# Multi-layer transformer forward pass with cross-attention and streamed mixture of experts

A Trainium2 kernel in Tile, and a series of changes to it. Each change is traced through the code, then its result is given.

The kernel runs a transformer forward pass over 256 tokens; its middle part is a mixture of 32 experts, taken in 16 units of one or two experts, with expert 0 handled beside them. Outside `overflow`, expert weights arrive in chunks of [128, 2, 512] through `load`, and `raws`, read by `nextraw` or, at `OVER`, by `takewhile`, names the pool and tag whose slot each chunk takes: `wraw`, `moeraw`, `mp`, `gbp` and some tags of `big`. For each chunk of a unit, except the first four, which are split beforehand, `stream` either multiplies the raw tile directly, when `NATIVE` and the unit bounds select it, or splits it into `high` on ScalarE and `low` on VectorE; TensorE accumulates the products in PSUM. Delayed work such as gathers, scatters and copies is queued with `at` and written out by `tick`, one tick per chunk. Tile orders the engines by tile accesses and slot releases, and `keep` holds the marked instructions in program order.

## The inputs

The reference program's inputs, by name, type and shape:

~~~text
x: float32 [1, 256, 1024]
mem: float32 [1, 256, 1024]
g_mem: float32 [1024]
rel_bias: float32 [32, 8]
g_mix: float32 [1, 1024]
w_in: float32 [1, 1024, 5136]
w_alpha_up: float32 [1, 16, 256]
b_alpha: float32 [1, 256]
g_gla_head: float32 [1, 4, 128]
w_proj_gla: float32 [1, 512, 1024]
w_proj_moba: float32 [1, 512, 1024]
w_out: float32 [1, 1024, 1024]
g_cross: float32 [1, 1024]
w_cq: float32 [1, 1024, 512]
w_ckv: float32 [1, 1024, 1024]
w_co: float32 [1, 512, 1024]
g_moe: float32 [1, 1024]
w_router_group: float32 [1, 1024, 4]
b_router_group: float32 [1, 4]
w_router_expert: float32 [1, 1024, 32]
b_router_expert: float32 [1, 32]
w_exp_gate: float32 [1, 32, 1024, 512]
w_exp_up: float32 [1, 32, 1024, 512]
w_exp_down: float32 [1, 32, 512, 1024]
g_final: float32 [1024]
norm_attn_2: float32 [2, 1024]
w_in_2: float32 [2, 1024, 5120]
b_gate_2: float32 [2, 2048]
diff_lambda_2: float32 [2, 4, 64]
diff_subln_2: float32 [2, 128]
w_o_diff_2: float32 [2, 512, 1024]
w_o_sb_2: float32 [2, 512, 1024]
w_out_2: float32 [2, 1024, 1024]
norm_ffn_2: float32 [2, 1024]
w_ffn_in_2: float32 [2, 1024, 5632]
w_ffn_out_2: float32 [2, 2816, 1024]
norm_final_2: float32 [1024]
~~~

## The kernel

This version passes the check below. Parts that the changes do not touch are left out, as marked.

~~~python
import collections
import functools
import itertools
import math
from contextlib import ExitStack
import numpy as np
import concourse.bass as bass
import concourse.tile as tile
from concourse import mybir
from concourse._compat import with_exitstack
F32 = mybir.dt.float32
F32R = mybir.dt.float32r
I32 = mybir.dt.int32
AF = mybir.ActivationFunctionType
ALU = mybir.AluOpType
AX = mybir.AxisListType
P = 128
T = 256
NT = T // P
D = 1024
KD = D // P
KC = 2
RAW = 4
MOE_RAW = 15
LAG = 3
PAST = 12
E0_DOWN = 44
E0_FIRST = 3
OVER = 11
GAINS = 8
NATIVE = (3, 8, 13)
NATIVE_FROM = 3
NATIVE_TO = 12
NATIVE_END = ()
EPS = 1e-6
NEG = -1e30
BUCKET_FROM = [16, 19, 21, 24, 27, 31, 35, 40, 46, 52, 59, 67, 77, 87, 99, 113]
def _bucket(d):
    return d if d < 16 else 16 + sum(d >= b for b in BUCKET_FROM) - 1
def make_consts():
    i = np.arange(P)
    s, c = i[:, None], i[None, :]
    f = np.float32
    cols = {}
    cols["ident"] = (s == c).astype(f)
    cols["tri16"] = ((s <= c) & (s // 64 == c // 64)).astype(f) / f(16.0)
    cols["nlincl"] = -(s >= c).astype(f)
    cols["nones"] = -np.ones((P, P), f)
    cols["ones"] = np.ones((P, P), f)
    cols["before"] = (s < c).astype(f)
    cols["kltq"] = (s < c).astype(f)
    cneg = np.where(c <= s, 0.0, NEG).astype(f)
    cols["cneg"] = np.concatenate([np.zeros((P, P), f), cneg, cneg], 1)
    e, r = np.arange(64)[None, :] // 32, np.arange(64)[None, :] % 32
# ... lines 55 to 60 left out
    for j in range(384):
        if j <= 255:
            oh[_bucket(255 - j), j] = 1.0
        else:
            oh[32, j] = NEG
    cols["bucket"] = oh
# ... lines 67 to 79 left out
GROUPS = (("ident", "ones", "before", "comb", "slots", "index", "down_from", "order"), ("tri16", "bucket"),
          ("cos", "sin", "cneg", "kltq", "nlincl", "nones"))
CONSTS, WHERE = make_consts()
@with_exitstack
def forward(ctx: ExitStack, tc: tile.TileContext, a: dict, out: bass.AP, dbg=None, upto=99):
    nc = tc.nc
    mm = nc.tensor.matmul
    const = ctx.enter_context(tc.tile_pool(name="const", bufs=1))
    big = ctx.enter_context(tc.tile_pool(name="big", bufs=1))
    wraw = ctx.enter_context(tc.tile_pool(name="wraw", bufs=RAW))
    whi = ctx.enter_context(tc.tile_pool(name="whi", bufs=4))
    wlo = ctx.enter_context(tc.tile_pool(name="wlo", bufs=4))
    tmp = ctx.enter_context(tc.tile_pool(name="tmp", bufs=2))
    gbp = ctx.enter_context(tc.tile_pool(name="gbp", bufs=1))
    sml = ctx.enter_context(tc.tile_pool(name="sml", bufs=3))
    psm = ctx.enter_context(tc.tile_pool(name="psm", bufs=4, space=bass.MemoryType.PSUM))
    pst = ctx.enter_context(tc.tile_pool(name="pst", bufs=2, space=bass.MemoryType.PSUM))
    psa = ctx.enter_context(tc.tile_pool(name="psa", bufs=2, space=bass.MemoryType.PSUM))
    dram = ctx.enter_context(tc.tile_pool(name="dram", bufs=1, space=bass.MemoryType.DRAM))
    def new(pool, shape, dt=F32, name="t", **kw):
        return pool.tile(shape, dt, name=name, tag=name, **kw)
    def bcast_rows(ap, n=P):
        return bass.AP(tensor=ap.tensor, offset=ap.offset, ap=[[0, n]] + [list(x) for x in ap.ap])
    x = new(big, [P, NT, D], name="x")
    ctab = {}
    def constants(pool, names, eng):
        first, end = WHERE[names[0]][0], sum(WHERE[names[-1]])
        v = new(pool, [P, end - first], name="c_" + names[0])
        eng.dma_start(out=v, in_=a["consts"][:, first:end])
        for k in names:
            ctab[k] = v[:, WHERE[k][0] - first:sum(WHERE[k]) - first]
# ... lines 111 to 117 left out
    def rstd_of(ss, n, dim, name):
        v = new(sml, [P, 8], name="v_" + name)
        nc.vector.tensor_scalar(v[:, :n], ss, 1.0 / dim, EPS, op0=ALU.mult, op1=ALU.add)
        r = new(sml, [P, 8], name="r_" + name)
        nc.gpsimd.tensor_tensor(r[:, :n], v[:, :n], mhalf[:, :n], op=ALU.pow)
        return r
    def gain(ap, pool=gbp, eng=nc.sync):
        g = new(pool, [P, D], name="gain")
        eng.dma_start(out=g, in_=bcast_rows(ap))
        return g
    def split(pool, shape, name):
        return new(pool, shape, F32R, name=name + "h"), new(pool, shape, F32R, name=name + "l")
    def free(ins):
        return ins
    def transpose_split(src, hi, lo, t, nk, scale=None, order=free):
        ps = new(pst, [P, 4, P], name="tp")
        for k in range(nk):
            order(nc.tensor.transpose(ps[:, k, :], src[:, k * P:(k + 1) * P], ident))
        h, l = hi[:, :, t * P:(t + 1) * P], lo[:, :, t * P:(t + 1) * P]
        if scale is None:
            order(nc.scalar.activation(h, ps[:, :nk], AF.Copy))
            order(nc.vector.tensor_sub(l, ps[:, :nk], h.bitcast(F32)))
        else:
            nc.scalar.activation(h, ps[:, :nk], AF.Copy, scale=scale)
            nc.vector.scalar_tensor_tensor(l, ps[:, :nk], scale, h.bitcast(F32), op0=ALU.mult, op1=ALU.subtract)
    def new_h(pool=big, pre="h"):
        return [split(pool, [P, 4, T], pre + n) for n in "AB"]
    def slices(*halves):
        return [(h[0][:, k], h[1][:, k]) for h in halves for k in range(h[0].shape[1])]
    class Norm:
        def __init__(self, g, pool=big, pre="h"):
            self.g, self.h = g, new_h(pool, pre)
            self.ss = new(sml, [P, 2, NT], name="ss" + pre)
        def feed(self, src, t, half, order=free):
            hs = slice(half * 512, half * 512 + 512)
            xg = new(tmp, [P, 512], name="xg")
            order(nc.vector.tensor_mul(xg, src, self.g[:, hs]))
            transpose_split(xg, *self.h[half], t, 4, order=order)
            sq = new(tmp, [P, 512], name="sq", bufs=1)
            order(nc.scalar.activation(sq, src, AF.Square, accum_out=self.ss[:, half, t:t + 1]))
        def done(self):
            s2 = new(sml, [P, NT], name="s2")
            nc.vector.tensor_add(s2, self.ss[:, 0], self.ss[:, 1])
            self.r = rstd_of(s2, NT, D, "n")
            self.xs = slices(*self.h)
            return self
        def scale(self, t):
            return self.r[:, t:t + 1]
    def norm_rows(src, g, out):
        ss = new(sml, [P, 1], name="ss")
        nc.scalar.activation(out, src, AF.Square, accum_out=ss)
        r = rstd_of(ss, 1, D, "n")
        nc.vector.scalar_tensor_tensor(out, src, r[:, 0:1], g, op0=ALU.mult, op1=ALU.mult)
    def scaled(dst, src, r, eng):
        if eng == "s":
            nc.scalar.activation(dst, src, AF.Copy, scale=r)
        else:
            nc.vector.tensor_scalar(dst, src, r, None, op0=ALU.mult)
    def keep(ins):
        return tc.keep_in_program_order(ins)
    def chunk(pool, tag, kc, n, dt=F32):
        v = new(pool, [P, KC, 512], dt, name=tag, **({"bufs": 2} if tag == "Y" else {}))
        return v if n == 512 else v.rearrange("p k n -> p (k n)")[:, 0:kc * n].rearrange("p (k n) -> p k n", n=n)
    def load(parts, kc, n, pool=wraw, tag="raw"):
        raw = chunk(pool, tag, kc, n)
        at = 0
        for src in parts:
            w = src.shape[1]
            nc.sync.dma_start(out=raw[:, :kc, at:at + w], in_=src.rearrange("(k p) n -> p k n", p=P))
            at += w
        return raw
    def high(raw, kc, n, order=free):
        h = chunk(whi, "wh", kc, n, F32R)
        order(nc.scalar.activation(h[:, :kc], raw[:, :kc], AF.Copy))
        return h
    def low(raw, h, kc, n, order=free):
        l = chunk(wlo, "wl", kc, n, F32R)
        order(nc.vector.tensor_sub(l[:, :kc], raw[:, :kc], h[:, :kc].bitcast(F32)))
        return l
    def halves(raw, kc, n, *order):
        h = high(raw, kc, n, *order)
        return h, low(raw, h, kc, n, *order)
    def wload(parts, kc, n):
        return halves(load(parts, kc, n), kc, n)
    def dense(xs, parts, n, evac, tail=1):
        nk = len(xs)
        ps = [new(psm, [P, 512], name="mm") for _ in range(NT)]
        step = KC if n == 512 else nk
        chunks = [(k0, min(step, nk - k0)) for k0 in range(0, nk, step)]
        def go(t, k0, kc, wh, wl):
            for i, (part, ww) in enumerate(((0, wh), (1, wh), (0, wl))):
                for k in range(kc):
                    mm(ps[t][:, :n], xs[k0 + k][part][:, t * P:(t + 1) * P], ww[:, k, :n],
                       start=(k0 == 0 and i == 0 and k == 0), stop=(k0 + kc == nk and i == 2 and k == kc - 1))
        held = []
        for c, (k0, kc) in enumerate(chunks):
            ww = wload([p[k0 * P:(k0 + kc) * P, :] for p in parts], kc, n)
            if c < len(chunks) - tail:
                for t in range(NT):
                    go(t, k0, kc, *ww)
            else:
                held.append((k0, kc, *ww))
        for t in range(NT):
            for c in held:
                go(t, *c)
            evac(t, ps[t])
    def add_to_x(xs, W, then=None):
        for half in range(2):
            hs = slice(half * 512, (half + 1) * 512)
            def evac(t, ps):
                nc.vector.tensor_add(x[:, t, hs], x[:, t, hs], ps)
                if then:
                    then(x[:, t, hs], t, half)
            dense(xs, [W[:, hs]], 512, evac, tail=3 if half else 1)
    def dump(name, ap):
        if dbg is not None and name in dbg:
            nc.sync.dma_start(out=dbg[name], in_=ap)
    gmix = gain(a["g_mix"][0], eng=nc.gpsimd)
    nc.scalar.preload_act_table_set("natural_log_exp_and_others")
    n1 = Norm(gmix)
    for t in range(NT):
        for half in range(2):
            n1.feed(x[:, t, half * 512:half * 512 + 512], t, half)
    n1.done()
    w_in = a["w_in"][0]
    mix = ExitStack()
    mp = mix.enter_context(tc.tile_pool(name="mixp", bufs=1))
    constants(mp, GROUPS[1][:1], nc.gpsimd)
# ... lines 246 to 251 left out
    for i, (part, ww) in enumerate(((0, wah), (1, wah), (0, wa_l))):
        for k in range(KD):
            mm(pt[:, 0:T], ww[:, k], n1.xs[k][part], start=(i == 0 and k == 0), stop=(i == 2 and k == KD - 1))
    alT = new(mp, [16, T], name="alT")
    nc.vector.tensor_copy(alT, pt[0:16, 0:T])
    pl = new(psa, [P, NT, 256], name="at")
    la = new(mp, [P, NT, 256], name="la")
    for t in range(NT):
        mm(pl[:, t], alT[:, t * P:(t + 1) * P], wal, start=True, stop=True)
        nc.vector.scalar_tensor_tensor(la[:, t], pl[:, t], n1.scale(t), bal, op0=ALU.mult, op1=ALU.add)
    az = new(mp, [P, 512], name="th", bufs=2).rearrange("p (t n) -> p t n", t=NT)
    nc.scalar.activation(az, la, AF.Abs)
# ... lines 264 to 283 left out
    qe, ke, qi, kd = [v.rearrange("p (j n) c -> p j (n c)", j=2) for v in (eqp, d1, bT, d2)]
    def evac(t, pp):
        qk = new(tmp, [P, 512], name="rows")
        scaled(qk, pp, n1.scale(t), "s")
        ps = new(pst, [P, 4, P], name="tp")
        for k in range(4):
            nc.tensor.transpose(ps[:, k, :], qk[:, k * P:(k + 1) * P], ident)
        ts = slice(t * P, (t + 1) * P)
        nc.vector.scalar_tensor_tensor(qe[:, :, ts], ps[:, 0:2], 0.125, qe[:, :, ts], op0=ALU.mult, op1=ALU.mult)
        nc.vector.tensor_mul(ke[:, :, ts], ke[:, :, ts], ps[:, 2:4])
        nc.vector.scalar_tensor_tensor(qi[:, :, ts], ps[:, 0:2], 0.125, qi[:, :, ts], op0=ALU.mult, op1=ALU.mult)
        nc.vector.tensor_mul(kd[:, :, ts], kd[:, :, ts], ps[:, 2:4])
    dense(n1.xs, [w_in[:, 0:512]], 512, evac)
    constants(mp, GROUPS[1][1:], nc.sync)
    constants(const, GROUPS[0][1:], nc.sync)
# ... lines 299 to 305 left out
    bdram = dram.tile([8, 384], F32, name="bdram")
    nc.gpsimd.dma_start(out=bdram, in_=brow)
    rdram = dram.tile([P, 8 * 384], F32, name="rdram")
# ... lines 309 to 334 left out
    def rows_into(dst, nrm):
        return lambda t, ps: scaled(dst[:, t], ps, nrm.scale(t), "sv"[t])
# ... lines 337 to 357 left out
    def rows_T(dst, nrm, scale=1.0):
        def evac(t, pp):
            qm = new(tmp, [P, 512], name="rows")
            scaled(qm, pp, nrm.scale(t), "vs"[t])
            ps = new(pst, [P, 4, P], name="tp")
            for k in range(4):
                nc.tensor.transpose(ps[:, k, :], qm[:, k * P:(k + 1) * P], ident)
            nc.scalar.activation(dst[:, :, t * P:(t + 1) * P], ps, AF.Copy, scale=scale)
        return evac
# ... lines 367 to 396 left out
    def softmax_scores(h, ps, qT, kT, rows, j):
        mm(ps[:, 0:256], qT[rows, j, P:2 * P], kT[rows, j, 0:256], start=True, stop=True)
        mm(ps[:, 256:384], qT[rows, j, 0:P], kT[rows, j, 0:P], start=True, stop=True)
# ... lines 400 to 410 left out
    def transpose_probs(p, pool):
        ps = new(pst, [P, 512], name="tp")
        for b in range(3):
            nc.tensor.transpose(ps[:, b * P:(b + 1) * P], p[:, b * P:(b + 1) * P], ident)
        pT = new(pool, [P, 3, P], name="pT", bufs=2)
        nc.any.tensor_copy(pT, ps[:, 0:384].rearrange("p (b q) -> p b q", b=3))
        return pT
# ... lines 418 to 440 left out
    def gates(nrm, zg, W, base, bias=None):
        for i in range(4):
            def evac(t, ps):
                dst = zg[:, i // 2, t, (i % 2) * 512:(i % 2) * 512 + 512]
                if bias is None:
                    scaled(dst, ps, nrm.scale(t), "s")
                else:
                    nc.vector.scalar_tensor_tensor(dst, ps, nrm.scale(t), bias[:, i * 512:(i + 1) * 512], op0=ALU.mult, op1=ALU.add)
            dense(nrm.xs, [W[:, base + 512 * i:base + 512 * (i + 1)]], 512, evac)
    def gate_tanh(zg):
        for i in range(2):
            nc.scalar.activation(zg[:, i], zg[:, i], AF.Tanh, scale=0.5)
    def merge(pool, zg, o1, o2, names, W1, W2, Wout, then):
        for half in range(2):
            hs = slice(half * 512, (half + 1) * 512)
            def evac(t, ps):
                nc.vector.scalar_tensor_tensor(zg[:, 0, t, hs], zg[:, 0, t, hs], 1.0, ps, op0=ALU.add, op1=ALU.mult)
            dense(slices(o1), [W1[:, hs]], 512, evac)
        halves = []
        for half in range(2):
            hs = slice(half * 512, (half + 1) * 512)
            m = split(pool, [P, 4, T], names[half])
            halves.append(m)
            def evac(t, ps):
                nc.vector.scalar_tensor_tensor(zg[:, 1, t, hs], zg[:, 1, t, hs], 1.0, ps, op0=ALU.add, op1=ALU.mult)
                nc.vector.tensor_add(zg[:, 0, t, hs], zg[:, 0, t, hs], zg[:, 1, t, hs])
                transpose_split(zg[:, 0, t, hs], *m, t, 4, scale=0.5)
# ... lines 468 to 484 left out
    rowp = rawstack.enter_context(tc.tile_pool(name="rowp", bufs=1, reuse_waits="tile"))
    moeraw = rawstack.enter_context(tc.tile_pool(name="moeraw", bufs=MOE_RAW, reuse_waits="tile"))
    def finish():
        for t in range(NT):
            nc.sync.dma_start(out=out[0, t * P:(t + 1) * P, :], in_=x[:, t])
    if upto <= 1:
        return finish()
    with tc.tile_pool(name="crossp", bufs=1, reuse_waits="tile") as cp:
# ... lines 493 to 496 left out
        for h in range(4):
            ps = new(psm, [P, NT, T], name="mm")
            for t in range(NT):
                mm(ps[:, t], qTc[:, h, t * P:(t + 1) * P], kTc[:, h], start=True, stop=True)
            nm = new(sml, [P, NT], name="nm")
            nc.vector.tensor_reduce(nm, ps, axis=AX.X, op=ALU.max, negate=True)
# ... lines 503 to 511 left out
        for h in range(4):
            p = pm[h]
            pt = new(pst, [P, NT, T], name="tp")
            for b in range(2):
                for t in range(NT):
                    nc.tensor.transpose(pt[:, b, t * P:(t + 1) * P], p[:, t, b * P:(b + 1) * P], ident)
            pT = new(cp, [P, NT, T], name="pTc", bufs=2)
            nc.any.tensor_copy(pT, pt)
            po = new(psa, [P, 512], name="at")
            for b in range(2):
                mm(po[:, 0:T], vc[:, b, h * P:(h + 1) * P], pT[:, b], start=(b == 0), stop=(b == 1))
            nc.scalar.activation(oT[0][:, h], po[:, 0:T], AF.Copy)
            nc.vector.tensor_sub(oT[1][:, h], po[:, 0:T], oT[0][:, h].bitcast(F32))
        gmoe = gain(a["g_moe"][0])
        xgm = new(cp, [P, NT, D], name="xgm")
        ssm = new(sml, [P, 2, NT], name="ssm")
        hTf = [new(big, [P, 4, T], F32R, name=n).bitcast(F32) for n in ("hAh", "hBh")]
        pl = []
        def logits(t, half):
            for k in range(4 * half, 4 * half + 4):
                keep(mm(pl[t][:, 0:36], hTf[half][:, k % 4, t * P:(t + 1) * P], wr[:, k], start=(k == 0), stop=(k == KD - 1)))
        def feed_moe(src, t, half):
            hs = slice(half * 512, half * 512 + 512)
            if half and t == 0:
                pl.extend(new(psm, [P, 512], name="mm") for _ in range(NT))
                for i in range(NT):
                    logits(i, 0)
            nc.vector.tensor_mul(xgm[:, t, hs], src, gmoe[:, hs])
            ps = new(pst, [P, 4, P], name="tp")
            for k in range(4):
                keep(nc.tensor.transpose(ps[:, k, :], xgm[:, t, half * 512 + k * P:half * 512 + (k + 1) * P], ident))
            sq = new(tmp, [P, 512], name="sq", bufs=1)
            nc.scalar.activation(sq, src, AF.Square, accum_out=ssm[:, half, t:t + 1])
            nc.scalar.copy(hTf[half][:, :, t * P:(t + 1) * P], ps)
            if half and t:
                logits(0, 1)
        xr = new(rowp, [P, NT, D], name="xr")
        wr = new(rowp, [P, KD, 36], name="wr")
        nc.gpsimd.dma_start(out=wr[:, :, 0:4], in_=a["w_router_group"][0].rearrange("(k p) n -> p k n", p=P))
# ... lines 551 to 553 left out
        nc.gpsimd.dma_start(out=rb[:, 4:36], in_=bcast_rows(a["b_router_expert"][0]))
        add_to_x(slices(oT), a["w_co"][0], feed_moe)
        ss = new(sml, [P, NT], name="s2")
        nc.vector.tensor_add(ss, ssm[:, 0], ssm[:, 1])
        rm = rstd_of(ss, NT, D, "m")
        logits(1, 1)
        lg = new(rowp, [P, NT, 36], name="lg")
        for t in range(NT):
            nc.vector.scalar_tensor_tensor(lg[:, t], pl[t][:, 0:36], rm[:, t:t + 1], rb, op0=ALU.mult, op1=ALU.add)
        for t in range(NT):
            keep(nc.scalar.activation(xr[:, t], xgm[:, t], AF.Copy, scale=rm[:, t:t + 1]))
    if upto <= 2:
        return finish()
    moe = ExitStack()
    mp = moe.enter_context(tc.tile_pool(name="moep", bufs=1, reuse_waits="tile"))
    mp2 = moe.enter_context(tc.tile_pool(name="moep2", bufs=1, reuse_waits="tile"))
    shared = [(big, "hAl"), (big, "hAh"), (big, "hBh")] + [(wraw, "raw")] * RAW
    free = [(moeraw, "raw")] * MOE_RAW + [(big, n) for n in ("kTc", "vc", "hBl")] + [(gbp, "gain")]
    raws = itertools.chain(shared[3:] + free + shared[:1], [(mp, "Y")] * 2, shared[3:] + free + shared[:1], itertools.cycle(shared[3:] + free + shared[:3]))
    closing = []
    def nextraw():
        return next(v for v in raws if not closing or v[0] is not big or v[1] in ("kTc", "vc"))
    wg, wu, wd = a["w_exp_gate"][0], a["w_exp_up"][0], a["w_exp_down"][0]
    def product(lhs, W, nk):
        acc = [new(psa, [P, 512], name="at") for _ in range(NT)]
        for k0 in range(0, nk, KC):
            raw = load([W[k0 * P:(k0 + KC) * P, :]], KC, 512, *nextraw())
            for t in range(NT):
                for k in range(KC):
                    keep(mm(acc[t], lhs(k0 + k, t), raw[:, k], start=(k0 + k == 0), stop=(k0 + k == nk - 1)))
                yield
        return acc
    e0 = []
    def expert0():
        def rows(k, t):
            return hTf[k // 4][:, k % 4, t * P:(t + 1) * P]
        acc = yield from product(rows, wg[0], KD)
        yield
        h0 = new(mp, [P, NT, 512], name="Y", bufs=2)
        for t in range(NT):
            keep(nc.scalar.activation(h0[:, t], acc[t], AF.Sigmoid, scale=rm[:, t:t + 1]))
            keep(nc.vector.scalar_tensor_tensor(h0[:, t], acc[t], rm[:, t:t + 1], h0[:, t], op0=ALU.mult, op1=ALU.mult))
        acc = yield from product(rows, wu[0], KD)
# ... lines 597 to 601 left out
        for t in range(NT):
            ps = new(pst, [P, 4, P], name="tp")
            for k in range(4):
                keep(nc.tensor.transpose(ps[:, k, :], h0[:, t, k * P:(k + 1) * P], ident))
            keep(nc.scalar.copy(hT0[:, :, t * P:(t + 1) * P], ps))
        e0.append(hT0)
    def expert0_down():
        hT0 = e0[0]
        for half in range(2):
            hs = slice(half * 512, (half + 1) * 512)
            acc = yield from product(lambda k, t: hT0[:, k, t * P:(t + 1) * P], wd[0, :, hs], 4)
            for t in range(NT):
                keep(nc.vector.scalar_tensor_tensor(x[:, t, hs], acc[t], wt[:, t, 0:1], x[:, t, hs], op0=ALU.mult, op1=ALU.add))
    side = expert0()
    for _ in range(E0_FIRST):
        next(side)
    def s3(name, n):
        return new(mp, [P, NT, n], name=name)
    def b3(v, n):
        return v.to_broadcast([P, NT, n])
# ... lines 622 to 625 left out
    def each(v):
        return v.rearrange("p t (g o) -> p t g o", o=1).to_broadcast([P, NT, 4, 8])
    def by_group(v):
        return v.rearrange("p t (g e) -> p t g e", g=4)
    tt, stt = nc.vector.tensor_tensor, nc.vector.scalar_tensor_tensor
    order, down_from = cst("order"), cst("down_from")
    def first_max(v, n, name, op=ALU.is_equal):
        m, at, mi, oh = s3("m" + name, 1), s3("at" + name, n), s3("mi" + name, 1), s3("oh" + name, n)
        nc.vector.tensor_reduce(m, v, axis=AX.X, op=ALU.max)
        for t in range(NT):
            stt(at[:, t], v[:, t], m[:, t], down_from[:, 0:n], op0=ALU.is_equal, op1=ALU.mult)
        nc.vector.tensor_reduce(mi, at, axis=AX.X, op=ALU.max)
        keep(tt(oh, at, b3(mi, n), op=op))
        return m, oh
    gm, others = first_max(lg[:, :, 0:4], 4, "g", ALU.not_equal)
    em = s3("em", 32)
    stt(by_group(em), each(others), NEG, by_group(lg[:, :, 4:36]), op0=ALU.mult, op1=ALU.add)
    m1, oh1 = first_max(em, 32, "a")
    em2 = s3("em2", 32)
    stt(em2, oh1, -3e38, em, op0=ALU.mult, op1=ALU.add)
    m2, oh2 = first_max(em2, 32, "b")
    am = new(mp, [P, NT, 32], F32R, name="am")
    keep(tt(am, oh1, oh2, op=ALU.add))
    pk = new(psm, [P, NT, 32], name="mm")
    keep(mm(pk[:, 0], before, am[:, 0], start=True, stop=True))
    keep(mm(pk[:, 1], before, am[:, 1], start=True, stop=False))
# ... lines 652 to 661 left out
    UNITS = [(1 + 2 * u, 2 + 2 * u) for u in range(7)] + [(15,)] + [(2 * u, 2 * u + 1) for u in range(8, 16)]
    last = len(UNITS) - 1
    agenda, clock = collections.defaultdict(list), [0]
    def at(n, fn, *args):
        if n <= 0:
            fn(*args)
        else:
            agenda[clock[0] + n].append((fn, args))
    def tick():
        clock[0] += 1
        for fn, args in agenda.pop(clock[0], ()):
            fn(*args)
    def flush():
        while agenda:
            tick()
    def select(u):
        n = sum(len(v) for v in UNITS[u:u + 2])
        e0 = UNITS[u][0]
        sel = sels[u] = new(mp2, [P, NT, 4, 32], name="sel")
        if n < 4:
            nc.gpsimd.memset(sel[:, :, n:], 0.0)
        keep(tt(sel[:, :, 0:n], key[:, :, e0:e0 + n].rearrange("p t (e o) -> p t e o", o=1).to_broadcast([P, NT, n, 32]),
                slots[:, None, None, :].to_broadcast([P, NT, n, 32]), op=ALU.is_equal))
    def take(u, k0):
        ps = new(pst, [P, 4, 2, 2, 32], name="tp")
        for k in range(4):
            for t in range(NT):
                keep(mm(ps[:, k].rearrange("p u e r -> p (u e r)"), xr[:, t, (k0 + k) * P:(k0 + k + 1) * P],
                        sels[u][:, t].rearrange("p e r -> p (e r)"), start=(t == 0), stop=(t == NT - 1)))
        return ps
    def put(k0, ps, units=(0, 1)):
        views = [(xs2[i][:, k0:k0 + 4, 0::2], ps[:, :, i]) for i in units]
        for v, src in views:
            keep(nc.scalar.copy(v[:, :, :, 0], src))
        for v, src in views:
            keep(tt(v[:, :, :, 1], src, v[:, :, :, 0].bitcast(F32), op=ALU.subtract))
    def gather(u, first, step, lag):
        select(u)
        for i in range(2):
            at(first + step * i, lambda k0: at(lag, put, k0, take(u, k0)), 4 * i)
# ... lines 702 to 724 left out
    wodram = dram.tile([16, T], F32, name="wodram")
    iddram = dram.tile([17], I32, name="iddram")
    def past_slots():
# ... lines 728 to 755 left out
        nc.gpsimd.dma_start(out=iddram.rearrange("(o n) -> o n", o=1), in_=ids)
    def parts(xf, e, nk, last, acc, W, col):
        def go(k0, *ww):
            for w in ww:
                for k in range(KC):
                    lhs = xf[:, k0 + k, e * 64:e * 64 + P]
                    keep(mm(acc, lhs.bitcast(F32) if len(ww) == 1 else lhs, w[:, k],
                            start=(e == 0 and k0 == 0 and w is ww[0] and k == 0),
                            stop=(e == last and k0 + KC == nk and w is ww[-1] and k == KC - 1)))
        return [(W[k0 * P:(k0 + KC) * P, col:col + 512], functools.partial(go, k0)) for k0 in range(0, nk, KC)]
    ahead, ready = collections.deque(), collections.deque()
    def stream(chunks, unit, native=NATIVE):
        for i, (src, go) in enumerate(chunks):
            if ready:
                go(*ready.popleft())
            else:
                raw = ahead.popleft() if ahead else load([src], KC, 512, *nextraw())
                go(*([raw] if i in native and NATIVE_FROM <= unit <= NATIVE_TO else halves(raw, KC, 512, keep)))
            tick()
    def flat(v):
        return v.rearrange("p k a b c -> p k (a b c)")
    def weights(u):
# ... lines 778 to 783 left out
        for d in range(2):
            nc.gpsimd.tensor_tensor(selw[:, :, 0:n, d], sel[:, :, 0:n],
                                    wt[:, :, ex[0]:ex[0] + n].rearrange("p t (e o) -> p t e o", o=1).to_broadcast([P, NT, n, 32]),
                                    op=ALU.mult)
        ps = new(psm, [P, 512], name="mm")
        def turn():
            for t in range(NT):
                nc.tensor.transpose(ps[:, t * P:(t + 1) * P], selw[:, t].rearrange("p e d r -> p (e d r)"), ident)
            at(LAG, read)
        def read():
            sT[u] = new(mp, [P, T], name="selT", bufs=4)
            keep(nc.scalar.copy(sT[u], ps[:, 0:T]))
        at(2, turn)
    def up_chunks(u, G=None, U=None):
        return [c for e, x_ in enumerate(UNITS[u]) for acc, W in ((G, wg), (U, wu))
                for c in parts(flat(xs2[u % 2]), e, KD, len(UNITS[u]) - 1, acc, W[x_], 0)]
    def up(u):
        G, U = new(psm, [P, 512], name="mm"), new(psm, [P, 512], name="mm")
        at(2 if u else PAST, weights, u)
        stream(up_chunks(u, G, U), u)
        gu = [new(tmp, [P, 512], name="rows") for _ in range(2)]
        ps = new(psm, [P, 2, 4, 64], name="mm")
        def read(i, v):
            keep(nc.scalar.copy(gu[i], v))
            for k in range(4):
                keep(mm(ps[:, i, k], gu[i][:, k * P:(k + 1) * P], comb, start=True, stop=True))
# ... lines 810 to 824 left out
    def down_chunks(u, Y=(None, None)):
        return [c for e, x_ in enumerate(UNITS[u]) for half in range(2)
                for c in parts(flat(hs2[u % 2]), e, 4, len(UNITS[u]) - 1, Y[half], wd[x_], half * 512)]
    def down(u):
        Y = [new(psa, [P, 512], name="at") for _ in range(2)]
        stream(down_chunks(u, Y), u)
        Yg[u] = new(mp, [P, 2, 512], name="Y", bufs=2)
        for half in range(2):
            at(LAG - 2 + 2 * half, lambda *v: keep(nc.scalar.copy(*v)), Yg[u][:, half], Y[half])
    def scatter(units, first, step, lag):
        def piece(t, half):
            hs = slice(half * 512, (half + 1) * 512)
            ps = new(pst, [P, 512], name="tp")
            for i, u in enumerate(units):
                mm(ps, sT[u][:, t * P:(t + 1) * P], Yg[u][:, half], start=(i == 0), stop=(i == len(units) - 1))
            at(lag, read, t, half, hs, ps)
        def read(t, half, hs, ps):
            keep(nc.vector.tensor_add(x[:, t, hs], x[:, t, hs], ps))
        for half in range(2):
            for t in range(NT):
                at(first + step * (2 * half + t), piece, t, half)
    def to_all(v):
        ps = new(pst, [P, 512], name="tp")
        keep(mm(ps, cst("ones")[0:1], v[0:1], start=True, stop=True))
        at(LAG, lambda: keep(nc.scalar.copy(v, ps)))
    def overflow():
        n = nc.values_load(ids[0:1, 16:17], min_val=0, max_val=15)
        hTo = [new(big, [P, 4, T], F32R, name=v).bitcast(F32) for v in ("hAh", "hBh")]
        hh = new(big, [P, 4, T], F32R, name="hAl").bitcast(F32)
        with tc.For_i(0, n, 1) as i:
            idt = new(mp, [1, 1], I32, name="idt")
            nc.sync.dma_start(out=idt, in_=iddram[bass.ds(i, 1)].rearrange("(o n) -> o n", o=1))
            for t in range(NT):
                for half in range(2):
                    hs = slice(half * 512, half * 512 + 512)
                    ps = new(pst, [P, 4, P], name="tp")
                    for k in range(4):
                        nc.tensor.transpose(ps[:, k, :], xr[:, t, half * 512 + k * P:half * 512 + (k + 1) * P], ident)
                    nc.scalar.copy(hTo[half][:, :, t * P:(t + 1) * P], ps)
            wot = new(mp, [P, NT], name="wot")
            nc.sync.dma_start(out=wot, in_=wodram[bass.ds(i, 1)].rearrange("o (t p) -> p (o t)", p=P))
            e = nc.values_load(idt[0:1, 0:1], min_val=0, max_val=31)
            for j in range(4):
                js = slice(j * P, (j + 1) * P)
                pg_, pu_ = new(psa, [P, 512], name="at"), new(psa, [P, 512], name="at")
                for ps, W in ((pg_, wg), (pu_, wu)):
                    ww = new(wraw, [P, KD, P], name="raw")
                    nc.sync.dma_start(out=ww, in_=W[bass.ds(e, 1), :, js].rearrange("o (k p) n -> p (o k) n", p=P))
                    for k in range(KD):
                        mm(ps[:, 0:T], ww[:, k], hTo[k // 4][:, k % 4], start=(k == 0), stop=(k == KD - 1))
                sg = new(tmp, [P, 512], name="rows")
                nc.scalar.activation(sg[:, 0:T], pg_[:, 0:T], AF.Sigmoid)
                nc.vector.tensor_mul(sg[:, 0:T], sg[:, 0:T], pg_[:, 0:T])
                nc.vector.tensor_mul(hh[:, j], sg[:, 0:T], pu_[:, 0:T])
            for half in range(2):
                hsl = slice(half * 512, (half + 1) * 512)
                py = [new(psa, [P, 512], name="at") for _ in range(NT)]
                for k0 in range(0, 4, KC):
                    ww = new(wraw, [P, KC, 512], name="raw")
                    nc.sync.dma_start(out=ww, in_=wd[bass.ds(e, 1), k0 * P:(k0 + KC) * P, hsl].rearrange("o (k p) n -> p (o k) n", p=P))
                    for t in range(NT):
                        for k in range(KC):
                            mm(py[t], hh[:, k0 + k, t * P:(t + 1) * P], ww[:, k], start=(k0 + k == 0), stop=(k0 + k == 3))
                for t in range(NT):
                    stt(x[:, t, hsl], py[t], wot[:, t:t + 1], x[:, t, hsl], op0=ALU.mult, op1=ALU.add)
    def spread(side, step=1):
        if next(side, at) is not at:
            at(step, spread, side, step)
    first = [load([src], KC, 512, *nextraw()) for src, _ in up_chunks(0)[:4]]
    firsth = [high(v, KC, 512, keep) for v in first]
    select(0)
    taken = [take(0, k0) for k0 in (0, 4)]
    for i in range(2):
        ready.append((firsth[i], low(first[i], firsth[i], KC, 512, keep)))
    for i in range(2):
        put(4 * i, taken[i], (0,))
    for i in range(2, 4):
        ready.append((firsth[i], low(first[i], firsth[i], KC, 512, keep)))
    for i in range(2):
        at(2, put, 4 * i, taken[i], (1,))
    at(LAG + 1, spread, shares())
    spread(side, 2)
    at(PAST, spread, past_slots(), LAG)
    at(E0_DOWN, spread, expert0_down())
    for u in range(last + 1):
        if u == last:
            closing.append(True)
        if u == last - 1:
            gf, g12 = xr[:, 0], xr[:, 1]
            nc.gpsimd.dma_start(out=gf[0:1], in_=bcast_rows(a["g_final"], 1))
            nc.gpsimd.dma_start(out=g12[0:1], in_=bcast_rows(a["norm_attn_2"][0], 1))
            nc.gpsimd.tensor_tensor(g12[0:1], g12[0:1], gf[0:1], op=ALU.mult)
            for i, (v, half) in enumerate(itertools.product((gf, g12), range(2))):
                at(GAINS + 2 * i, to_all, v[:, half * 512:half * 512 + 512])
        up(u)
        if u == OVER:
            for (src, _), v in zip(down_chunks(u - 1) + up_chunks(u + 1), itertools.takewhile(lambda v: v not in shared, raws)):
                ahead.append(load([src], KC, 512, *v))
            overflow()
        if u % 2 and u < last:
            gather(u + 1, 1, 2, 3)
        if u:
            down(u - 1)
            if u % 2 == 0:
                scatter([u - 2, u - 1], LAG + 2, 3, 2)
    sums = [[new(psm, [P, 512], name="mm") for _ in range(NT)] for _ in range(2)]
    Y = [new(psa, [P, 512], name="at") for _ in range(2)]
    Yg[last] = new(mp, [P, 2, 512], name="Y", bufs=2)
    n3 = Norm(g12)
    ss2 = new(sml, [P, 2, NT], name="ss2")
    def hs(half):
        return slice(half * 512, half * 512 + 512)
    def add(t, half, u):
        lhs, rhs = (ident, x[:, t, hs(half)]) if u is None else (sT[u][:, t * P:(t + 1) * P], Yg[u][:, half])
        keep(mm(sums[half][t], lhs, rhs, start=(u is None), stop=(u == last)))
    def rows_out(half):
        keep(nc.scalar.copy(Yg[last][:, half], Y[half]))
    both = [(t, half) for half in range(2) for t in range(NT)]
    for i, v in enumerate(both):
        at(1 + i, add, *v, None)
        at(5 + i, add, *v, last - 1)
    chunks = down_chunks(last, Y)
    stream([chunks[i] for i in (0, 1, 4, 5, 2, 3, 6, 7)], NATIVE_TO, NATIVE_END)
    flush()
    rows_out(0)
    rows_out(1)
    xg, tp = {}, {}
    def feed(v):
        t, half = v
        xg[v] = new(tmp, [P, 512], name="xg")
        keep(nc.vector.tensor_mul(xg[v], sums[half][t], g12[:, hs(half)]))
    def turn(v):
        tp[v] = new(pst, [P, 4, P], name="tp")
        for k in range(4):
            keep(nc.tensor.transpose(tp[v][:, k, :], xg[v][:, k * P:(k + 1) * P], ident))
    def place(v, part):
        t, half = v
        h, l = (w[:, :, t * P:(t + 1) * P] for w in n3.h[half])
        if part == 0:
            keep(nc.scalar.activation(h, tp[v], AF.Copy))
        else:
            keep(nc.vector.tensor_sub(l, tp[v], h.bitcast(F32)))
    def store(v):
        t, half = v
        keep(nc.scalar.copy(x[:, t, hs(half)], sums[half][t]))
    a0, a1, b0, b1 = both
    for v in (a0, a1):
        add(*v, last)
        store(v)
        feed(v)
    turn(a0)
    add(*b0, last)
    place(a0, 0)
    place(a0, 1)
    turn(a1)
    add(*b1, last)
    store(b0)
    feed(b0)
# ... lines 983 to 991 left out
    place(b1, 1)
    for t, half in both:
        sq = new(tmp, [P, 512], name="sq", bufs=1)
        nc.scalar.activation(sq, x[:, t, hs(half)], AF.Square, accum_out=n3.ss[:, half, t:t + 1])
    n3.done()
    for t, half in both:
        v = x[:, t, hs(half)]
        nc.vector.tensor_mul(v, v, gf[:, hs(half)])
        sq = new(tmp, [P, 512], name="sq", bufs=1)
        nc.scalar.activation(sq, v, AF.Square, accum_out=ss2[:, half, t:t + 1])
# ... lines 1002 to 1015 left out
    const2 = ctx.enter_context(tc.tile_pool(name="const2", bufs=1, reuse_waits="tile"))
# ... lines 1017 to 1019 left out
    def heads8(v):
        return v.rearrange("p (h d) -> p h d", h=8)
    def layer(l, nrm, nxt):
        lam_init = 0.8 - 0.6 * math.exp(-0.3 * l)
        W = a["w_in_2"][l]
        tc.keep_in_program_order(nc.scalar.preload_act_table_set("natural_log_exp_and_others"))
        with tc.tile_pool(name="attp%d" % l, bufs=1, reuse_waits="tile") as ap:
# ... lines 1027 to 1040 left out
            def to_T(src, dst, t, scale=1.0):
                ps = new(pst, [P, 4, P], name="tp")
                for k in range(4):
                    nc.tensor.transpose(ps[:, k, :], src[:, k * P:(k + 1) * P], ident)
                nc.scalar.activation(dst[:, :, t * P:(t + 1) * P], ps, AF.Copy, scale=scale)
            qkT = [new(ap, [P, 4, T], name=n) for n in ("dqT", "dkT")]
            for i in range(2):
                def evac(t, ps):
                    ra, rb_ = new(tmp, [P, 512], name="rows"), new(ap, [P, 512], name="th", bufs=2)
                    src, a8, b8, r = heads8(ps), heads8(ra), heads8(rb_), nrm.scale(t)
                    def times(o, v, c):
                        nc.vector.scalar_tensor_tensor(o, v, r, c.to_broadcast(list(o.shape)), op0=ALU.mult, op1=ALU.mult)
                    times(a8, src, ct[:, t:t + 1])
                    times(b8[:, :, 0:32], src[:, :, 32:64], snt[:, t:t + 1, 0:32])
                    times(b8[:, :, 32:64], src[:, :, 0:32], snt[:, t:t + 1, 32:64])
                    nc.vector.tensor_add(ra, ra, rb_)
                    to_T(ra, qkT[i], t, scale=0.125 if i == 0 else 1.0)
# ... lines 1058 to 1106 left out
            def diag(v):
                return v.rearrange("p (b q) -> p b q", b=3)[:, 0::2]
# ... lines 1109 to 1141 left out
        F = Wf.shape[1] // 2
        NF = F // P
        with tc.tile_pool(name="ffnp%d" % l, bufs=1, reuse_waits="tile") as fp:
            gT = split(fp, [P, NF, T], "gT")
            for b in range(F // 256):
                def evac(t, ps):
                    sg = new(tmp, [P, 512], name="rows")[:, 0:256]
                    r = n5.scale(t)
                    nc.scalar.activation(sg, ps[:, 0:256], AF.Sigmoid, scale=r)
                    nc.vector.scalar_tensor_tensor(sg, ps[:, 0:256], r, sg, op0=ALU.mult, op1=ALU.mult)
                    nc.vector.scalar_tensor_tensor(sg, ps[:, 256:512], r, sg, op0=ALU.mult, op1=ALU.mult)
                    transpose_split(sg, gT[0][:, 2 * b:2 * b + 2], gT[1][:, 2 * b:2 * b + 2], t, 2)
# ... lines 1154 to 1162 left out
        def __init__(self):
            self.g = gain(a["norm_final_2"])
            self.ss = new(sml, [P, 2, NT], name="ssl")
# ... lines 1166 to 1175 left out
        def done(self):
            return None
    layer(1, n4, Last)
_INS = ['x', 'mem', 'g_mem', 'rel_bias', 'g_mix', 'w_in', 'w_alpha_up', 'b_alpha', 'g_gla_head', 'w_proj_gla',
# ... lines 1180 to 1183 left out
def kernel(**inputs):
# ... lines 1185 to 1188 left out
    for name in _INS + ["consts"]:
        v = CONSTS if name == "consts" else np.ascontiguousarray(inputs[name])
        arrays[f"in_{name}_dram"] = v
        args[name] = nc.dram_tensor(f"in_{name}_dram", v.shape, mybir.dt.from_np(v.dtype), kind="ExternalInput").ap()
    out = nc.dram_tensor("out_dram", (1, T, D), F32, kind="ExternalOutput").ap()
# ... lines 1194 to 1198 left out
~~~

## The check

Each version is built for the chip and then run in the instruction-level simulator with its race detector on. The run must end, and the outputs must be finite and agree with the reference within bounds. A version can fail by a data race (a PSUM bank conflict among them), a semaphore race, a deadlock, NaN or inf, wrong values, a read of memory that it has not written, or a refusal by the build. The simulator fills memory that was never written with NaN and refuses most reads of bytes that still belong to an earlier tile. Tile gives a tile its slot at its first write; tiles of one tag take their slots in the order in which the code first writes them, while other ready work may be reordered; a deadlock over slots is found when the kernel is built.

## Change 1, to the kernel above

~~~diff
--- before.py
+++ after.py
@@ -28,9 +28,9 @@
 E0_FIRST = 3
 OVER = 11
 GAINS = 8
-NATIVE = (3, 8, 13)
+NATIVE = (3,11)
 NATIVE_FROM = 3
-NATIVE_TO = 12
+NATIVE_TO = 13
 NATIVE_END = ()
 EPS = 1e-6
 NEG = -1e30
@@ -572,7 +572,7 @@
     raws = itertools.chain(shared[3:] + free + shared[:1], [(mp, "Y")] * 2, shared[3:] + free + shared[:1], itertools.cycle(shared[3:] + free + shared[:3]))
     closing = []
     def nextraw():
-        return next(v for v in raws if not closing or v[0] is not big or v[1] in ("kTc", "vc"))
+        return next(v for v in raws if not closing or v[0] not in (big, gbp) or v[1] in ("kTc", "vc"))
     wg, wu, wd = a["w_exp_gate"][0], a["w_exp_up"][0], a["w_exp_down"][0]
     def product(lhs, W, nk):
         acc = [new(psa, [P, 512], name="at") for _ in range(NT)]
~~~

The change sets `NATIVE` to `(3,11)` and `NATIVE_TO` to 13, and makes `nextraw` skip `gbp` once `closing` is set. Two things are to be checked: whether each `raw` tile multiplied unsplit is released by its matmuls before its slot's next load is needed, and whether the slots that `nextraw` still yields in the last unit serve every load without a circular wait.

`NATIVE` now selects chunks 3 and 11 of a 16-chunk `up` stream and chunk 3 of a `down` stream, in units 3 to 13. Such a `raw` has two readers, the `keep(mm(...))` pair over `KC` in `go`, and `stream` calls `go` before `tick()` and before the next `load`. The pair needs only rows and an accumulator from earlier lines. Chunk 11 ends `G` with `k0` equal to 6; with one operand `w is ww[-1]` is true, so `stop` fires on its second matmul. Each slot is freed by lines that precede the load wanting it.

`closing` is set before `up(15)`. Of the 26 cycle entries the filter keeps four `wraw`, fifteen `moeraw`, `kTc` and `vc`: 21, repeated without end. The last unit makes 16 + 8 + 8 = 32 loads. Units 14 and 15 lie above 13 and `NATIVE_END` is empty, so `high` and `low` read every chunk before the next load. `gf` and `g12` are halves of `xr` and occupy none of these slots. Every wait points back to an earlier line.

Verdict: it passes the check.

Result: the version passed the check.

## Change 2, to the kernel above

~~~diff
--- before.py
+++ after.py
@@ -30,7 +30,7 @@
 GAINS = 8
 NATIVE = (3, 8, 13)
 NATIVE_FROM = 3
-NATIVE_TO = 12
+NATIVE_TO = 14
 NATIVE_END = ()
 EPS = 1e-6
 NEG = -1e30
@@ -572,7 +572,7 @@
     raws = itertools.chain(shared[3:] + free + shared[:1], [(mp, "Y")] * 2, shared[3:] + free + shared[:1], itertools.cycle(shared[3:] + free + shared[:3]))
     closing = []
     def nextraw():
-        return next(v for v in raws if not closing or v[0] is not big or v[1] in ("kTc", "vc"))
+        return next(v for v in raws if not closing or v[0] not in (big, gbp) or v[1] in ("kTc", "vc"))
     wg, wu, wd = a["w_exp_gate"][0], a["w_exp_up"][0], a["w_exp_down"][0]
     def product(lhs, W, nk):
         acc = [new(psa, [P, 512], name="at") for _ in range(NT)]
~~~

The change raises `NATIVE_TO` from 12 to 14 and makes `nextraw` skip `gbp` as well as most of `big` once `closing` is set. Two things are to be checked: whether the unsplit chunks of units 13 and 14 release their slots before later loads need them, and whether the shifted slot sequence after `closing` leaves every load a slot that earlier readers free.

With `NATIVE_TO` at 14, chunks 3, 8 and 13 of `up(13)` and `up(14)`, and chunk 3 of `down(13)` and `down(14)`, go to `go` as `[raw]`. Each is read by two kept matmuls, one per `k` in `range(KC)`, written before `tick()` and before `stream` loads again. Their other operands are rows placed earlier and an accumulator that chunk 0, 2 or 4 has already started. Both units hold two experts, so none of these chunks carries `start` or `stop`. The two matmuls depend on no later load, and the slot is free for its next tile, even where the tag has one slot.

After `closing`, a pass yields four `wraw`, fifteen `moeraw`, `kTc` and `vc`, 21 entries for 16 + 8 + 8 = 32 loads. Chunk 3 of `down(14)` is read by its two matmuls; every other chunk is read by `high` and `low`, since unit 15 exceeds 14 and `NATIVE_END` is empty. All these readers stand before the following load. `gf` and `g12` lie in `xr`, so no slot in the pass is held across loads, and no circle forms.

Verdict: it passes the check.

Result: the version passed the check.

## Change 3, on top of change 2

~~~diff
--- before.py
+++ after.py
@@ -572,7 +572,7 @@
     raws = itertools.chain(shared[3:] + free + shared[:1], [(mp, "Y")] * 2, shared[3:] + free + shared[:1], itertools.cycle(shared[3:] + free + shared[:3]))
     closing = []
     def nextraw():
-        return next(v for v in raws if not closing or v[0] not in (big, gbp) or v[1] in ("kTc", "vc"))
+        return next(v for v in raws if not closing or v[0] is not big or v[1] in ("kTc", "vc"))
     wg, wu, wd = a["w_exp_gate"][0], a["w_exp_up"][0], a["w_exp_down"][0]
     def product(lhs, W, nk):
         acc = [new(psa, [P, 512], name="at") for _ in range(NT)]
~~~

The change restores the earlier filter in `nextraw`, so that the `gain` slot of `gbp` is again handed out after `closing` is set, while `NATIVE_TO` stays 14. Two things are to be checked: whether each chunk loaded into `gain` during the last unit is released before that slot's next tile needs it, and whether unsplit chunks up to unit 14 free their slots in time for that order.

After `closing`, a pass of the cycle yields four `wraw`, fifteen `moeraw`, `kTc`, `vc` and `gain`, 22 entries. The last unit makes 16 + 8 + 8 = 32 loads, so it meets the one-slot `gain` tag once or twice, and two such meetings lie 22 loads apart. `stream` hands each chunk either to `halves`, whose `high` and `low` are its readers, or straight to `go`, whose two matmuls are. Both stand before the next `load`. `gf` is `xr[:, 0]`, so nothing else sits in `gain` during these loads. The printed `gain` call that follows, in `Last`, comes after `flush()`. Each tile of the slot therefore waits only for readers written before it.

For unit 14 the unsplit chunks are 3, 8 and 13 of `up` and 3 of `down`. Each needs two kept matmuls on rows and accumulators from earlier lines, and takes no `whi` or `wlo` slot. `tick()` runs once per chunk on either path, so the agenda keeps its order. Their slots are released without waiting for any later load.

Verdict: it passes the check.

Result: the version passed the check.

## Change 4, to the kernel above

~~~diff
--- before.py
+++ after.py
@@ -30,7 +30,7 @@
 GAINS = 8
 NATIVE = (3, 8, 13)
 NATIVE_FROM = 3
-NATIVE_TO = 12
+NATIVE_TO = 13
 NATIVE_END = ()
 EPS = 1e-6
 NEG = -1e30
~~~

The change raises `NATIVE_TO` from 12 to 13, so that the chunks of unit 13 listed in `NATIVE` are multiplied unsplit. Two things are to be checked: whether each such `raw` tile is released by its matmuls before the next load or `Norm` tile needs its slot, and whether `go` with one weight operand gives `G`, `U` and `Y` complete sums with correct `start` and `stop` flags.

Unit 13 is `(26, 27)`, so `up(13)` streams 16 chunks and leaves 3, 8 and 13 unsplit, and `down(13)` streams 8 and leaves 3. Each unsplit `raw` is read by two kept matmuls, written before the next `load`. They use rows and an accumulator from earlier lines, so even a one-slot tag of `big` is released without help from a later load. `n3 = Norm(g12)` first writes its `big` tiles in `place`, after `flush()`, and `closing` has stopped `nextraw` from naming those tags since `up(15)`. The final `stream` passes `NATIVE_TO` but also the empty `NATIVE_END`, so it stays split.

`low` stores `raw` minus `high`, so one product with `raw` covers both weight parts. `G` gets 6 × 4 + 2 × 2 = 28 matmuls and `U` gets 7 × 4 + 2 = 30; `Y` gets 16 and 14. `start` falls on chunks 0 and 4 of `up` and 0 and 2 of `down`; `stop` falls on 11 and 15, and on 5 and 7. All of these are split. Each accumulator fills its own 2 KiB bank, so the Trainium skill's page "PSUM — Partial Sum Buffer" gives addition after the first matmul.

Verdict: it passes the check.

Result: the version passed the check.

## Change 5, on top of change 4

~~~diff
--- before.py
+++ after.py
@@ -572,7 +572,7 @@
     raws = itertools.chain(shared[3:] + free + shared[:1], [(mp, "Y")] * 2, shared[3:] + free + shared[:1], itertools.cycle(shared[3:] + free + shared[:3]))
     closing = []
     def nextraw():
-        return next(v for v in raws if not closing or v[0] is not big or v[1] in ("kTc", "vc"))
+        return next(v for v in raws if not closing or v[0] not in (big, gbp) or v[1] in ("kTc", "vc"))
     wg, wu, wd = a["w_exp_gate"][0], a["w_exp_up"][0], a["w_exp_down"][0]
     def product(lhs, W, nk):
         acc = [new(psa, [P, 512], name="at") for _ in range(NT)]
@@ -910,7 +910,7 @@
         if u == last:
             closing.append(True)
         if u == last - 1:
-            gf, g12 = xr[:, 0], xr[:, 1]
+            gf, g12 = new(gbp, [P, D], name="gain"), chunk(moeraw, "raw", KC, 512).rearrange("p k n -> p (k n)")
             nc.gpsimd.dma_start(out=gf[0:1], in_=bcast_rows(a["g_final"], 1))
             nc.gpsimd.dma_start(out=g12[0:1], in_=bcast_rows(a["norm_attn_2"][0], 1))
             nc.gpsimd.tensor_tensor(g12[0:1], g12[0:1], gf[0:1], op=ALU.mult)
~~~

The change makes `nextraw` skip `gbp` once `closing` is set, and moves `gf` and `g12` from `xr` to new tiles in `gbp` and `moeraw`. Two things are to be checked: whether no chunk takes the `gain` slot between the allocation of `gf` at `last - 1` and its last read, and whether `moeraw` loads can proceed while `g12` holds one slot.

`gf` is first written at `last - 1`, unit 14, before `up(14)`; `closing` is set one unit later. In between, `up(14)` and `down(13)` call `nextraw` 16 + 8 = 24 times with `gbp` still allowed. The printed calls up to the end of `up(11)` come to 272: 12 for expert 0, 4 in `first`, 256 in streams. Fifty use up the chained lists, and 222 leave the 26-entry cycle at index 14. At `OVER`, `takewhile` hands out indices 14 to 22 and consumes 23. Then 23 loads and unit 13's 24 lead to index 19, `kTc`. The fourth load of `up(14)`, index 22, names `gain`, whose one slot `gf` holds.

That chunk belongs to `G` of unit 14. Without it `down(14)`, `Yg[14]`, `add(*v, last - 1)`, `sums` and `store` cannot finish. The last printed reader of `gf`, `nc.vector.tensor_mul(v, v, gf[:, hs(half)])`, needs the stored `x`, so load and `gf` wait for each other.

`g12` leaves 14 `moeraw` slots, enough for chunks read before the next load; they stop only behind this circle.

Verdict: it deadlocks.

Result: the version deadlocked.

~~~text
DeadlockException: Deadlock detected!
Tile gain_6492 (needed by I-6493, InstDMACopy from kernel.py::186) is waiting for a slot of tag 'gain' (without tag= or offset=, a tile's tag is its name) of pool 'gbp' (bufs=1); all of that tag's slots are held by gain_6449.
Tile raw_6747 (needed by I-6748, InstDMACopy from kernel.py::186) is waiting for a slot of tag 'raw' (without tag= or offset=, a tile's tag is its name) of pool 'moeraw' (bufs=15); all of that tag's slots are held by raw_6450, raw_6581, raw_6593, raw_6604, raw_6616, raw_6627, raw_6647, raw_6658, raw_6668, raw_6683, raw_6687, raw_6703, raw_6713, raw_6723, raw_6736.
[cut]
~~~
